# A change to a kernel

A Trainium2 kernel in raw Bass. Each change is traced through the code before it is run; then its result is given, and at the end why.

## The inputs

From the reference program:

~~~python
D_MODEL = 1024
BATCH = 1
SEQ = 512
DEPTH = 2
DEC_BATCH = 8
DEC_SEQ = 1
PAST_LEN = 4096
PAGE_SIZE = 128
N_EVEN = (DEPTH + 1) // 2
N_ODD = DEPTH // 2
D_A = D_MODEL // 2
D_B = D_MODEL // 2
N_HEADS = 8
HEAD_DIM = D_A // N_HEADS
N_KV_HEADS = 2
Q_PER_KV = N_HEADS // N_KV_HEADS
IDX_HEADS = 8
IDX_DIM = 64
TOPK_MAX = 256
Q_BLOCK = 128
N_BUCKETS = 32
REL_MAX_EXACT = N_BUCKETS // 2
REL_MAX_DIST = 128
RG_BLOCKS = 8
RG_BLOCK = D_B // RG_BLOCKS
RG_CONV = 4
RG_C = 8.0
D_C = D_MODEL
CHUNK = 128
C_GROUPS = 8
C_GROUP_DIM = D_C // C_GROUPS
D_FF = 256 * ((8 * D_MODEL // 3 + 255) // 256)
FFN_CONV = 3
EPS = 1e-6
AB_SPLITS = (N_HEADS * HEAD_DIM, N_KV_HEADS * HEAD_DIM, N_KV_HEADS * HEAD_DIM,
             IDX_HEADS * IDX_DIM, IDX_DIM, IDX_HEADS, D_B, D_B)
P_AB = sum(AB_SPLITS)
kernel_name = 'hybrid_dsa_rglru_gmlp_step'
~~~

The reference program's inputs, by name, type and shape:

~~~text
x_prompt: float32 [1, 512, 1024]
x_sample: float32 [8, 1, 1024]
cache_k: float32 [1, 320, 128, 2, 64]
cache_v: float32 [1, 320, 128, 2, 64]
cache_idx_k: float32 [1, 320, 128, 64]
state_rglru_h: float32 [1, 8, 512]
state_rglru_conv: float32 [1, 8, 3, 512]
state_ffn_conv: float32 [2, 8, 2, 2816]
page_table: int32 [8, 32]
norm_mix: float32 [2, 1024]
norm_ffn: float32 [2, 1024]
norm_final: float32 [1024]
rel_bias: float32 [32, 8]
w_in_ab: float32 [1, 1024, 2376]
w_out_ab: float32 [1, 1024, 1024]
rg_conv_w: float32 [1, 4, 512]
rg_conv_b: float32 [1, 512]
rg_wa: float32 [1, 8, 64, 64]
rg_ba: float32 [1, 512]
rg_wx: float32 [1, 8, 64, 64]
rg_bx: float32 [1, 512]
rg_lambda: float32 [1, 512]
w_in_c: float32 [1, 1024, 2048]
b_in_c: float32 [1, 2048]
sgu_norm: float32 [1, 1024]
sgu_w: float32 [1, 8, 128, 128]
sgu_b: float32 [1, 8, 128]
w_out_c: float32 [1, 1024, 1024]
ffn_w_up: float32 [2, 1024, 5632]
ffn_conv_w: float32 [2, 3, 2816]
ffn_conv_b: float32 [2, 2816]
ffn_w_down: float32 [2, 2816, 1024]
~~~

## The kernel

This version passes the check below. Parts that the changes do not touch are left out, as marked.

~~~python
import math
from contextlib import ExitStack
import numpy as np
import concourse.bass as bass
from concourse import mybir
ACT = mybir.ActivationFunctionType
ALU = mybir.AluOpType
AX = mybir.AxisListType
F32 = mybir.dt.float32
F32R = mybir.dt.float32r
BF16 = mybir.dt.bfloat16
I32 = mybir.dt.int32
P = 128
D = 1024
KT_D = D // P
SEQ, DEC = 512, 8
T = SEQ + DEC
# ... lines 18 to 22 left out
STAGES = [("in_ab", 10, 1), ("out_ab", 4, 1), ("up0", NF, 1), ("down0", 4, 3),
          ("in_c", 8, 1), ("out_c", 4, 1), ("up1", NF, 1), ("down1", 4, 3)]
S0, G0 = {}, {}
_s = _g = 0
for _n, _groups, _per in STAGES:
    S0[_n], G0[_n] = _s, _g
# ... lines 29 to 43 left out
def vec_columns():
    at, out = 0, {}
    for name, n in (("norm_mix", 16), ("norm_ffn", 16), ("norm_final", 8), ("b_in", 16), ("sgu_norm", 8),
# ... lines 47 to 52 left out
VC, NVEC = vec_columns()
class Chain:
    def __init__(self, eng, sem):
        self.eng, self.sem, self.base, self.n = eng, sem, 0, 0
# ... lines 57 to 67 left out
def build_step(nc, ins, outs):
# ... lines 69 to 71 left out
    with ExitStack() as ctx:
        sem = lambda name: ctx.enter_context(nc.semaphore(name))
        base = 16512
        limit = nc.sbuf_usable_end
        def at(name, shape, dt, offset):
            size = int(np.prod(shape[1:])) * (2 if dt == BF16 else 4)
            assert offset % 32 == 0 and offset + size <= limit, (name, offset, size, limit)
            return nc.alloc_sbuf_tensor_at(name, shape, dt, offset=offset)
# ... lines 80 to 86 left out
        res = at("res", [P, KT_D, T], F32, o_res)
        xh = at("xh", [P, KT_D, T], F32R, o_xn)
        xl = at("xl", [P, KT_D, T], F32R, o_xn + KT_D * T * 4)
# ... lines 90 to 97 left out
        xn = [at(f"xn{i}", [P, T], F32, o_tmp + 8320 + 2080 * i) for i in range(3)]
# ... lines 99 to 105 left out
        vecs = at("vecs", [P, NVEC], F32, o_const + 1024)
# ... lines 107 to 114 left out
        o_relu = o
# ... lines 116 to 152 left out
        ikt = [at(f"ikt{i}", [P, 4, P], F32, o_tmp + 2048 * i) for i in range(4)]
        kv = at("kv", [P, 4, 4, 2 * P], F32, o_ik)
        mrow = at("mrow", [P, DEC * 8], F32, o_relu + 7232)
        kst = at("kst", [P, DEC, 2 * P], F32, o_h)
        wor = at("wor", [P, 4, 4, 256], F32, o_h + 8192)
        qpad = at("qpad", [P, DEC * P + P], F32, o_ik - 5120)
# ... lines 159 to 164 stand in the diff
        sq1 = at("sq1", [P, 2, T], F32, o_gg + 4160)
        hot_b = at("hot_b", [P, 16, 32], F32, o_qi)
        hott = at("hott", [P, 2, NK], F32, o_qi + 2048)
        pickb = [at(f"pickb{n}", [P, P * (n + 1)], BF16, o_qi + 4128 + P * n * (n + 1)) for n in range(NCH)]
        identb = at("identb", [P, P], BF16, o_qi + 4128 + P * 20)
        o = o_tmp
# ... lines 171 to 219 left out
        lg = [at(f"lg{i}", [P, SEQ], F32, o_relu + 2048 * i) for i in range(2)]
        pr = [at(f"pr{i}", [P, SEQ], F32, o_relu + 4096 + 2048 * i) for i in range(2)]
# ... lines 222 to 244 left out
        xn_done, x_hi, x_lo = sem("xn_done"), sem("x_hi"), sem("x_lo")
# ... lines 246 to 276 left out
        kv_in = [sem(f"kv_landed{q}") for q in range(4)]
        hot_done, hot_mm, hot_ev, kt_mm, kt_ev = (sem("hot_done"), sem("hot_mm"), sem("hot_ev"), sem("kt_mm"),
                                                  sem("kt_ev"))
        qpad_done, last_done, sl_mm, smin_done, sexp_done = (sem("qpad_done"), sem("last_done"), sem("sl_mm"),
                                                             sem("smin_done"), sem("sexp_done"))
        diag_done, st_mm, st_ev, pv_mm = (sem("diag_done"), sem("st_mm"), sem("st_ev"), sem("pv_mm"))
        half_added, d_wor, late_mm, late_done, at64_done = (sem("half_added"), sem("d_wor"), sem("late_mm"),
# ... lines 284 to 289 stand in the diff
                                                         sem("e_done"), sem("sqrt_done"))
        ix_done, u_done, hs_done, rg_done = (sem("ix_done"), sem("u_done"), sem("hs_done"),
                                                       sem("rg_done"))
        vn_tr, vn_ev = sem("vn_tr"), sem("vn_ev")
        qk_done, lg_done, p_done, pt_mm, pt_ev, ao_done, at_tr, at_ev = (
            sem("qk_done"), sem("lg_done"), sem("p_done"), sem("pt_mm"), sem("pt_ev"),
            sem("ao_done"), sem("at_tr"), sem("at_ev"))
# ... lines 297 to 304 left out
        def norm_tile(n):
            return {0: rstd0, 3: xn[0]}.get(n, rstd)
        block = ctx.enter_context(nc.Block())
        col = lambda name, n: vecs[:, VC[name] + n:VC[name] + n + 1]
# ... lines 309 to 311 left out
        LAST_READ = {"out_ab": (S0["up0"], 0), "in_c": (S0["out_c"], 7), "out_c": (S0["up1"], 14 + 21)}
        FILL = {"in_ab": 0, "out_ab": 1, "up0": 2, "in_c": 3, "out_c": 4, "up1": 5}
# ... lines 314 to 339 left out
        def _(sp):
            sp.dma_start(vecs[:], vec).then_inc(d_vec, 16)
# ... lines 342 to 345 left out
            for g in range(4):
                sp.dma_start(res[:, 2 * g:2 * g + 2, :], x_t[:, 2 * g:2 * g + 2, :]).then_inc(d_x[g], 16)
# ... lines 348 to 353 left out
            for s in range(2, 10):
# ... lines 355 to 357 left out
                if s == 3:
                    sp.wait_ge(f_ev, 2)
                    for h in range(2):
                        sp.dma_start(bass.AP(scratch.ap().tensor, h * 8 * 640, [[2 * 8 * 640, 4], [640, 8], [1, 640]]),
                                     fneg[4 * h:4 * h + 4, :].rearrange("p (a c) -> p a c", a=1).broadcast_to((4, 8, 640)))\
# ... lines 363 to 404 left out
            sp.wait_ge(late_done, 1)
# ... lines 406 to 426 left out
            load_loop(16, S0["down0"] - 16)
            load_down(S0["down0"])
# ... lines 429 to 432 left out
            load_loop(S0["in_c"], 8 + 4 + NF)
            load_down(S0["down1"])
# ... lines 435 to 443 left out
        def _(act):
            ch = Chain(act, astep)
            def split(s, slot, n=8):
                act.wait_ge(landed[slot], 16 * (s // 2 + 1) if isinstance(s, int) else s)
                act.activation(w_h[slot][:, 0:n, :], w_raw[slot][:, 0:n, :], ACT.Copy).then_inc(w_hi, 1)
            def squares(n, g, done):
# ... lines 450 to 453 left out
                return act.activation(dst[:], res[:, 2 * g:2 * g + 2, :], ACT.Square).then_inc(done, 1)
# ... lines 455 to 459 left out
            def fill_high(fill, k, source, ready, value):
                act.wait_ge(ready, value)
                act.activation(xh[:, k, :], source, ACT.Copy).then_inc(x_hi, 1)
            split(0, 0)
            act.wait_ge(d_vec, 16)
            for k in range(KT_D):
                act.wait_ge(d_x[k // 2], 16)
                act.activation(xh[:, k, :], res[:, k, :], ACT.Copy, scale=col("norm_mix", k)).then_inc(x_hi, 1)
            act.wait_ge(f_mm, 1)
            act.activation(fneg[:, 0:512], ps[0:8, 4, :], ACT.Copy, scale=-1.0).then_inc(f_ev, 1)
            act.activation(fneg[:, 512:640], ps[0:8, 5, 0:128], ACT.Copy, scale=-1.0).then_inc(f_ev, 1)
# ... lines 471 to 484 left out
            def evac_unit(u):
# ... lines 486 to 488 left out
                act.activation(flat(ikt[u % 4][:]), ps[:, 4 + u % 2, :], ACT.Copy).then_inc(ev_a, 1)
# ... lines 490 to 521 left out
            for n in range(8):
                w, j = n % 2, n // 2
                act.wait_ge(gate_mm, n + 1)
                act.activation(halves((rr if w == 0 else ii)[:, j, :]), ps[:, 3 + 2 * (n % 2):5 + 2 * (n % 2), 0:HT],
                               ACT.Sigmoid, bias=col("rg_ba" if w == 0 else "rg_bx", j)).then_inc(sig_done, 1)
# ... lines 527 to 550 left out
            def p_turned(i):
# ... lines 552 to 555 left out
                act.activation(ptt[i % 2][:, 0:nk], ps[:, 4 + i % 2, 0:nk], ACT.Copy).then_inc(pt_ev, 1)
            def p_outs(blk):
                act.wait_ge(at_tr, blk + 1)
                act.activation(xh[:, 4:8, blk * P:(blk + 1) * P], ps[:, 3 + 3 * (blk % 2), :].rearrange("p (j c) -> p j c", j=4),
                               ACT.Copy).then_inc(at_hi, 1)
                if blk == NCH - 1:
                    act.wait_ge(at_hi, NCH)
                    act.activation(nmin[:, 0:1], nmin[:, 0:1], ACT.Copy).then_inc(x_hi, 4)
# ... lines 564 to 577 left out
            def keys_turned(q):
                act.wait_ge(kt_mm, q + 1)
                act.activation(kst[:, 4 * (q // 2):4 * (q // 2) + 4, P * (q % 2):P * (q % 2) + P],
                               ps[:, 4 + q % 2, :].rearrange("p (s c) -> p s c", s=4), ACT.Copy).then_inc(kt_ev, 1)
            def weights_turned(n):
                act.wait_ge(st_mm, n + 1)
                act.activation(pts[:, 2 * n:2 * n + 2, :], ps[:, 5, 2 * n * P:2 * (n + 1) * P].rearrange("p (h c) -> p h c", h=2),
                               ACT.Copy).then_inc(st_ev, 1)
# ... lines 586 to 590 left out
            def hot_turned():
                act.wait_ge(hot_mm, 1)
                act.activation(hott[:, :, 0:2 * P], ps[:, 6, :].rearrange("p (n c) -> p n c", n=2), ACT.Copy).then_inc(hot_ev, 1)
# ... lines 594 to 597 left out
            def x_tile_free(stage, k):
                if k == 7:
                    act.wait_ge(slab_done, LAST_READ[stage][0])
                else:
                    act.wait_ge(x_read, LAST_READ[stage][1] + k + 1)
            def fill_scaled(norm, fill, tiles, stage=None):
                for k in tiles:
                    if stage is not None:
                        x_tile_free(stage, k)
                    fill_high(fill, k, xn[k % 3][:], xn_done, 8 * (norm - 1 if norm < 3 else norm - 2) + k + 1)
            def group_squares(name, norm, g):
                act.wait_ge(b_free, G0[name] + g + 1)
                if g >= 2:
                    act.wait_ge(acc_done, 3 * norm + g - 1)
                squares(norm, g, a_free)
            def out_stage(name, norm, fill):
                for g in range(3):
                    split_next(S0[name] + g)
                    group_squares(name, norm, g)
                fill_scaled(norm, fill, range(6), name)
                group_squares(name, norm, 3)
                fill_scaled(norm, fill, (6, 7), name)
                split_next(S0[name] + 3)
                norm_root(norm)
            def up_stage(layer):
                name = f"up{layer}"
                with act.Fori(0, NF // 2) as i:
                    for r in range(2):
                        s = S0[name] + r + i * 2
                        f = layer * NF + r + i * 2
                        act.wait_ge(slab_done, s + 1)
                        act.wait_ge(landed[r], 16 * ((S0[name] + 2) // 2 + 1) + i * 16)
                        act.activation(w_h[r][:], w_raw[r][:], ACT.Copy).then_inc(w_hi, 1)
# ... lines 631 to 633 left out
                        act.activation(hh[:, bass.ds(i * 2 + r, 1), :].rearrange("p a t -> p (a t)"), hf[r][:],
                                       ACT.Copy).then_inc(h_hi, 1)
            def down_stage(layer, norm):
                name = f"down{layer}"
                for q in range(12):
                    if q < 11:
                        split_next(S0[name] + q, 6 if q % 3 == 0 else 8)
                    if q % 3 == 2:
                        group_squares(name, norm, q // 3)
                        if layer == 0:
                            fill_scaled(norm, FILL["in_c"], (2 * (q // 3), 2 * (q // 3) + 1))
                split_next(S0[name] + 11)
                norm_root(norm)
            split_next(10)
            act.wait_ge(x_lo, 12)
            group_squares("out_ab", 1, 0)
# ... lines 650 to 653 left out
            group_squares("out_ab", 1, 1)
            sample_exp(0)
            keys_turned(2)
            keys_turned(3)
            weights_turned(0)
            split_next(12)
# ... lines 660 to 666 stand in the diff
            norm_root(1)
            act.wait_ge(d_out, 16 * 2)
            act.wait_ge(d_kvi, 48)
            up_stage(0)
            down_stage(0, 2)
            act.dma_start(wm[:], sgu_w).then_inc(d_sgu, 16)
# ... lines 673 to 675 left out
            def turned(half):
                for k in range(KT_D):
                    if turned_in(k) == half:
                        act.wait_ge(vtr, k + 1)
                        act.activation(vnat[:, k, :], ps[:, 4 + k % 2, :], ACT.Copy).then_inc(vev, 1)
            for g in range(8):
                dst, j = (vtc, 2 * g) if g < 4 else (ut, 2 * g - 8)
                bcol = (8 + j) if g < 4 else j
                if g < 4:
                    split_next(S0["in_c"] + g)
                turned(2 * g)
                act.wait_ge(a_free, G0["in_c"] + g + 1)
                act.activation(dst[:, j, :], dst[:, j, :], ACT.Gelu_apprx_tanh, bias=col("b_in", bcol)).then_inc(gelu_b, 1)
# ... lines 689 to 691 left out
                if 4 <= g < 7:
                    split_next(S0["in_c"] + g)
                if g == 7:
                    for k in range(6):
                        x_tile_free("in_c", k)
                        fill_high(4, k, ut[:, k, :], z_done, k + 1)
                act.wait_ge(b_free, G0["in_c"] + g + 1)
                act.activation(dst[:, j + 1, :], dst[:, j + 1, :], ACT.Gelu_apprx_tanh,
                               bias=col("b_in", bcol + 1)).then_inc(gelu_b, 1)
# ... lines 701 to 705 left out
            for k in range(6, KT_D):
                x_tile_free("in_c", k)
                fill_high(4, k, ut[:, k, :], z_done, k + 1)
            split_next(S0["in_c"] + 7)
            act.wait_ge(vnorm, 8)
            act.dma_start(cv_o, vtc[:, :, SEQ:T]).then_inc(d_out, 16)
            out_stage("out_c", 4, FILL["up1"])
            act.wait_ge(d_out, 16 * 3)
            up_stage(1)
            for q in range(11):
                split_next(S0["down1"] + q, 6 if q % 3 == 0 else 8)
                if q % 3 == 2:
                    group_squares("down1", 5, q // 3)
            for t in range(2):
                act.wait_ge(last_add, t + 1)
                act.activation(last_sq[:, t, :], res[:, 6 + t, :], ACT.Square).then_inc(last_sqs, 1)
            act.wait_ge(stat_mm, 6)
            act.activation(token_rs[0:104, 0:5], ps[0:104, 0:5, 0], ACT.Sqrt, scale=1.0 / D, bias=epsc[0:104])\
                .then_inc(root_in, 1)
# ... lines 725 to 731 stand in the diff
                        pe.wait_ge(x_wait[0], x_wait[1] + k0 + k + 1)
                    if middle is not None and k == 4:
                        middle()
                    for t in range(2):
                        if t1_free is not None and k == 0 and t == 1:
                            pe.wait_ge(b_free, t1_free)
                        wh = w_h[slot][:, k, t * P:(t + 1) * P]
                        wl = w_l[slot][:, k, t * P:(t + 1) * P]
                        out = [ps[:, 4 * parity + 2 * t + h, 0:HT] for h in range(2)]
# ... lines 741 to 746 stand in the diff
                            ins = pe.matmul(out[h], wl, hi[h], start=False, stop=(last and k == nk - 1))
                    if read is not None and k < 7:
                        ins.then_inc(read, 1)
                ins.then_inc(slab_done, 1)
            def free(g):
                pe.wait_ge(a_free, g - 1)
# ... lines 753 to 839 left out
            def by_tiles(s, a_ready, b_ready, beside, g, x_wait=None):
                slot = s % 2
                pe.wait_ge(w_lo, s + 1)
                for t in range(2):
                    if g >= 1:
                        pe.wait_ge(a_free if t == 0 else b_free, a_ready if t == 0 else b_ready)
                    for k in range(8):
                        if x_wait is not None and t == 0:
                            pe.wait_ge(x_wait, k + 1)
                        wh = w_h[slot][:, k, t * P:(t + 1) * P]
                        wl = w_l[slot][:, k, t * P:(t + 1) * P]
                        for h in range(2):
                            out = ps[:, 2 * t + h, 0:HT]
                            pe.matmul(out, wh, xh[:, k, h * HT:(h + 1) * HT], start=(k == 0), stop=False)
                            pe.matmul(out, wh, xl[:, k, h * HT:(h + 1) * HT], start=False, stop=False)
                        for h in range(2):
                            ins = pe.matmul(ps[:, 2 * t + h, 0:HT], wl, xh[:, k, h * HT:(h + 1) * HT], start=False,
# ... lines 857 to 859 left out
                        elif t == 1 and s == S0["in_c"] + 7:
                            ins.then_inc(x_read, 1)
                        beside(g, 8 * t + k)
            for g in range(10):
                by_tiles(g, g, g, beside, g, x_lo if g == 0 else None)
# ... lines 865 to 1012 left out
            def sample_rows(tiles):
                pe.wait_ge(at64_done, 1)
                pe.wait_ge(d_wor, 64)
                for k in tiles:
                    for j in range(4):
                        ins = pe.matmul(ps[:, 4, P + 8 * k:P + 8 * k + 8], wor[:, k // 2, j, (k % 2) * P:(k % 2 + 1) * P],
                                        at64[:, j, :], start=(j == 0), stop=(j == 3))
                ins.then_inc(late_mm, 1)
            def beside_out(g, step):
# ... lines 1022 to 1049 left out
                if n == 45:
                    weights_turn(0)
                if n == 46:
                    sample_logits(1)
                if n == 47:
                    sample_values(0)
                if n == 51:
# ... lines 1057 to 1064 stand in the diff
                order = [(t, k) for t in range(2) for k in range(8)]
                if g == 0:
                    order = [(t, k) for t in range(2) for k in range(4)]
                    order += [(0, 4), (1, 4), (0, 5), (1, 5), (0, 6), (0, 7), (1, 6), (1, 7)]
                for step, (t, k) in enumerate(order):
                    if k == 0 and g == 0:
                        pe.wait_ge(lg_done, 32)
                        pe.wait_ge(at_ev, NCH - 1)
                    elif k == 0 and t == 0:
                        pe.wait_ge(half_added, g)
                    elif k == 0:
                        pe.wait_ge(b_free, s)
                    if g == 0:
                        pe.wait_ge(x_lo, 8 + k + 1)
                    wh = w_h[slot][:, k, t * P:(t + 1) * P]
                    wl = w_l[slot][:, k, t * P:(t + 1) * P]
                    for h in range(2):
                        out = ps[:, 2 * t + h, 0:HT]
                        pe.matmul(out, wh, xh[:, k, h * HT:(h + 1) * HT], start=(k == 0), stop=False)
                        pe.matmul(out, wh, xl[:, k, h * HT:(h + 1) * HT], start=False, stop=False)
                    for h in range(2):
                        ins = pe.matmul(ps[:, 2 * t + h, 0:HT], wl, xh[:, k, h * HT:(h + 1) * HT], start=False, stop=(k == 7))
                    if k == 7:
                        ins.then_inc(half_done if t == 0 else slab_done, 1)
                    elif t == 1 and g == 3:
                        ins.then_inc(x_read, 1)
                    beside_out(g, step)
            p_work(32)
# ... lines 1093 to 1103 stand in the diff
                use_slab(1, 1, S0[name] + 1, True, True, xh, xl)
            def out_stage(name):
                pe.wait_ge(a_free, G0[name])
                with pe.Fori(0, 2) as i:
                    for r in range(2):
                        free(G0[name] + r + i * 2)
                        use_slab(r, r, S0[name] + r + i * 2, True, True, xh, xl,
                                     x_wait=(x_lo, 8 * FILL[name]) if r == 0 else None,
# ... lines 1112 to 1118 stand in the diff
                        use_slab(r, r, S0[name] + 2 + r + i * 2, True, True, xh, xl)
            def down_stage(layer):
                name = f"down{layer}"
                with pe.Fori(0, 2) as i:
                    for r in range(6):
                        q = r % 3
                        if q == 0:
                            free(G0[name] + r // 3 + i * 2)
                        use_slab(r % 2, r // 3, S0[name] + r + i * 6, q == 0, q == 2, hh, hl,
                                 k0=8 * q, nk=6 if q == 2 else 8, x_wait=(h_lo, NF * layer) if r < 3 else None)
            up_stage(0, 1)
            down_stage(0)
            first_slabs("in_c", 2)
            with pe.Fori(0, 1) as i:
                for r in range(2):
                    free(G0["in_c"] + 2 + r + i * 2)
                    use_slab(r, r, S0["in_c"] + 2 + r + i * 2, True, True, xh, xl)
            def beside_u(g, step):
                if g == 4 and step == 9:
                    stats(3, (acc_done, 12), (a_free, G0["in_c"] + 4), (b_free, G0["in_c"] + 4))
# ... lines 1139 to 1158 left out
            for g in range(4, 8):
                ready = G0["in_c"] + (g if g > 4 else 3)
                by_tiles(S0["in_c"] + g, ready, ready, beside_u, g)
# ... lines 1162 to 1165 left out
            def token_squares(src, ready, value, first, last):
                pe.wait_ge(ready, value)
# ... lines 1168 to 1172 left out
            pe.wait_ge(b_free, G0["down1"] + 3)
# ... lines 1174 to 1186 left out
        def _(dve):
            ch = Chain(dve, vstep)
            tt, ts, stt = dve.tensor_tensor, dve.tensor_scalar, dve.scalar_tensor_tensor
            def split(s, slot, n=8):
                dve.wait_ge(w_hi, s + 1)
                tt(w_l[slot][:, 0:n, :], w_raw[slot][:, 0:n, :], w_h[slot][:, 0:n, :].bitcast(F32),
                   ALU.subtract).then_inc(w_lo, 1)
            def add_squares(n, g, ready, value):
                dve.wait_ge(ready, value)
# ... lines 1196 to 1209 left out
            for k in range(KT_D):
                dve.wait_ge(x_hi, k + 1)
                stt(xl[:, k, :], res[:, k, :], col("norm_mix", k), xh[:, k, :].bitcast(F32), ALU.mult,
                    ALU.subtract).then_inc(x_lo, 1)
# ... lines 1214 to 1252 left out
            def topk_rounds(first, n):
                for q in range(first, first + n):
# ... lines 1255 to 1260 left out
                    if q % ROUNDS == ROUNDS - 1:
                        ts(pickb[blk][:], pick[blk][:], -3.2e38, BIG, ALU.is_ge, ALU.mult).then_inc(topk_done, 1)
            def accumulate(i):
# ... lines 1264 to 1267 left out
                if h == 0:
                    ts(pick[blk][:], r, w, None, ALU.mult).then_inc(score_acc, 1)
# ... lines 1270 to 1272 left out
            def sample_operands():
# ... lines 1274 to 1279 left out
                tt(mrow[0:8, :].rearrange("p (b h) -> p b h", h=8),
                   ident[0:8, 0:8].rearrange("p (a h) -> p a h", a=1).broadcast_to((8, DEC, 8)),
                   wit[0:8, SEQ:T].rearrange("p (b a) -> p b a", a=1).broadcast_to((8, DEC, 8)), ALU.mult).then_inc(wib_rhs, 1)
            def decay_constants():
                L = [lamt[:, n, :] for n in range(8)]
                lam = vecs[:, VC["rg_lam"]:VC["rg_lam"] + 4]
                stt(L[0], lam, -1.0, lam, ALU.mult, ALU.max).then_inc(sp_z, 1)
                dve.wait_ge(sp_e, 1)
                ts(L[2], L[1], 1.0, None, ALU.add).then_inc(sp_z, 1)
                dve.wait_ge(sp_z, 2)
                dve.wait_ge(sp_l, 1)
                ch.link(ts(L[4], L[2], -1.0, 1e-30, ALU.add, ALU.max))
# ... lines 1292 to 1296 left out
                ch.link(ts(L[5], lam, -1.0, 0.0, ALU.mult, ALU.max))
                ch.link(tt(L[4], L[4], L[5], ALU.add))
                ts(L[5], L[4], -16.0, None, ALU.mult)
                ts(L[6], L[4], 8.0, None, ALU.mult)
                ts(L[7], L[4], -8.0, None, ALU.mult).then_inc(sp_c, 1)
            def convolution():
# ... lines 1303 to 1306 left out
                for j in range(4):
                    for tap in range(4):
                        w = col("rg_w", 4 * tap + j)
                        for part in range(2):
                            dst = xc[:, j, 0:SEQ] if part == 0 else xc[:, j, SEQ:T]
                            src = xr[:, j, tap:tap + SEQ] if part == 0 else quads[:, j, :, tap]
                            if tap == 0:
                                ins = ts(dst, src, w, col("rg_b", j), ALU.mult, ALU.add)
# ... lines 1315 to 1320 left out
            def score(b):
                dve.wait_ge(sc_mm, b + 1)
                w = wib[:, b:b + 1, :].broadcast_to((P, NT, 8))
# ... lines 1324 to 1327 left out
            def page_columns():
                dve.wait_ge(d_const, 48)
                ts(pgi[:, 0, :], pg2[:], 4, None, ALU.logical_shift_right)
                ch.link(ts(pgi[:, 1, :], pg2[:], 15, None, ALU.bitwise_and))
                ch.link(dve.tensor_copy(pgf[:], pgi[:]))
                ts(pgc[:, 0, :], pgf[:, 0, :], float(16 * P), None, ALU.mult)
                ch.link(ts(pgc[:, 1, :], pgf[:, 1, :], float(P), None, ALU.mult))
            def page_terms_out():
                dve.tensor_copy(ptab[:, NK:NK + 1], col("chunk", 0))
                dve.tensor_copy(ptab[:, NK + 1:NK + 3], pgc[:, :, 0])
                tt(ptab[:, NK + 3:NK + 4], pgc[:, 0, 1:2], pgc[:, 0, 0:1], ALU.subtract)
                ch.link(tt(pgf[:, 0, 0:1], pgc[:, 1, 1:2], pgc[:, 1, 0:1], ALU.subtract))
                ts(ptab[:, NK + 4:NK + 5], pgf[:, 0, 0:1], float(-P), None, ALU.add).then_inc(page_terms, 1)
            rounds = {4: (0, 0, 3), 5: (4, 6, 2), 6: (4, 5, 2), 7: (4, 6, 3), 8: (0, 0, 2), 9: (4, 3, 0)}
            q = 0
            for g in range(10):
                if g < 9:
                    split(g + 1, (g + 1) % 2)
                if g == 0:
                    norm_scale(0)
                    dve.wait_ge(d_pt, 16)
                    ts(rows[:], pt[:], 4.0, col("row_mod4", 0), ALU.mult, ALU.add).then_inc(rows_done, 1)
# ... lines 1350 to 1400 left out
            for n in range(2):
                wide = qpad[:, 4 * P * n:4 * P * n + 640].rearrange("p (s c) -> p s c", c=160)
                for h in range(2):
                    part = slice(64 * h, 64 * h + 64)
                    ins = dve.tensor_copy(wide[part, :, 4 * h:4 * h + 4],
                                          qt[part, :, SEQ + 4 * n:SEQ + 4 * n + 4].rearrange("p j s -> p s j"))
            ins.then_inc(qpad_done, 1)
            def key_halves():
                bits = sc2[:].bitcast(I32)
                dve.wait_ge(d_sc2, 32)
                ch.link(ts(sc2[:], sc2[:], 0.0, None, ALU.add))
                ch.link(ts(i1[:], bits, 31, -2 ** 31, ALU.arith_shift_right, ALU.bitwise_or))
                ch.link(tt(i2[:], bits, i1[:], ALU.bitwise_xor))
                ch.link(ts(i1[:], i2[:], 16, 65535, ALU.logical_shift_right, ALU.bitwise_and))
                dve.tensor_copy(keys, i1[:])
                dve.tensor_copy(hi_k[:], i1[:])
                ch.link(ts(i2[:], i2[:], 65535, None, ALU.bitwise_and))
# ... lines 1418 to 1420 left out
            def compare(rnd):
# ... lines 1422 to 1424 left out
                stt(cmpb[:], keys, zero1 if k == 0 else bis_d[(rnd - 1) % 2], threshold(k).broadcast_to((P, NK)),
                    ALU.subtract, ALU.is_ge, accum_out=cntb[:, rnd % 2:rnd % 2 + 1]).then_inc(cmp_done, 1)
# ... lines 1427 to 1429 left out
            def decide(rnd):
                dve.wait_ge(cnt_mm, rnd + 1)
                ch.link(ts(bis_d[rnd % 2], counts[:, rnd % 2:rnd % 2 + 1], TOPK_S - 0.5, weight(rnd % 16), ALU.is_ge,
# ... lines 1433 to 1458 left out
            def p_divide(blk):
# ... lines 1460 to 1462 left out
                tt(ao[blk % 2][:].rearrange("p (h d) -> p h d", d=64),
                   ps[:, 3 + 3 * (blk % 2), :].rearrange("p (h d) -> p h d", d=64),
                   sumr[:, blk, :].rearrange("p (h a) -> p h a", a=1).broadcast_to((P, 8, 64)), ALU.mult).then_inc(ao_done, 1)
            def attention_low(blk):
                cols = slice(blk * P, (blk + 1) * P)
                dve.wait_ge(at_hi, blk + 1)
                return tt(xl[:, 4:8, cols], ps[:, 3 + 3 * (blk % 2), :].rearrange("p (j c) -> p j c", j=4),
                          xh[:, 4:8, cols].bitcast(F32), ALU.subtract).then_inc(at_ev, 1)
            dve.memset(xl[:, 4:8, SEQ:T].bitcast(F32), 0.0)
            dve.memset(xh[:, 4:8, SEQ:T].bitcast(F32), 0.0)
            key_halves()
            dve.wait_ge(blocks_b, 1)
            for rnd in range(32):
# ... lines 1476 to 1494 left out
                if rnd == 15:
                    found(t_hi, 0)
                    ch.link(ts(hi_k[:], hi_k[:], t_hi, 65536.0, ALU.subtract, ALU.mult))
                    ch.link(tt(keys, hi_k[:], lo_k[:], ALU.add))
            found(t_lo, 1)
            all_ones = ones[:, 0:1].broadcast_to((P, NK))
            ts(gt[:], keys, t_lo, 0.0, ALU.is_gt, ALU.add, accum_out=cntb[:, 2:3])
            ts(eq[:], keys, t_lo, 0.0, ALU.is_equal, ALU.add, accum_out=cntb[:, 3:4]).then_inc(sel_cnt, 1)
# ... lines 1503 to 1506 left out
            ch.link(ts(need, tied, -1.0, float(TOPK_S), ALU.mult, ALU.add))
# ... lines 1508 to 1511 left out
            for n in range(2):
                dve.tensor_copy(hott[:, n, 2 * P:NK], col("new0", 0))
            ts(last2[:, 0:1], eq[:, 2 * P:NK], BIG, None, ALU.mult)
            ts(last2[:, 1:2], eq[:, 2 * P:NK], -BIG, BIG, ALU.mult, ALU.add).then_inc(last_done, 1)
# ... lines 1516 to 1519 left out
            ts(base1, before_me, 0.0, None, ALU.add)
            ch.link(stt(row_end, before_me, 0.0, cntb[:, 4:5], ALU.add, ALU.add))
            ts(ptab[:, 0:NK], pre[:], base1, None, ALU.add)
            ch.link(ts(past_end[:], slots[:], row_end, None, ALU.is_ge))
            ch.link(stt(inrow[:], slots[:], base1, past_end[:], ALU.is_ge, ALU.subtract))
            for n in range(2):
                ts(inrow2[n][:], inrow[:], col("even", n), None, ALU.mult).then_inc(in_row, 1)
            def slot_row(i):
# ... lines 1528 to 1532 left out
                ts(cmpb[:], ps[:, bank, 0:NK], col("slot", h), 0.0, ALU.is_le, ALU.add, accum_out=loc[:, i:i + 1])
# ... lines 1534 to 1541 left out
            def hot_buckets():
                ch.link(tt(gpos[:], loc[:], gcol[:, :, 0], ALU.add))
                ch.link(tt(dge[:], gpos[:].rearrange("p (s a) -> p s a", a=1).broadcast_to((P, 16, 33)),
                           dthr.rearrange("p (a j) -> p a j", a=1).broadcast_to((P, 16, 33)), ALU.is_le))
                tt(hot_b[:], dge[:, :, 1:33], dge[:, :, 0:32], ALU.subtract).then_inc(hot_done, 1)
            def add_half(g, t):
                dve.wait_ge(half_done if t == 0 else slab_done, 10 + g + 1)
                for h in range(2):
                    r = res[:, 2 * g + t, h * HT:(h + 1) * HT]
                    ins = tt(r, ps[:, 2 * t + h, 0:HT], r, ALU.add)
                ins.then_inc(half_added if t == 0 else b_free, 1)
# ... lines 1553 to 1555 left out
            def sample_weights(n):
                dve.wait_ge(sexp_done, n + 1)
                ch.link(dve.reciprocal(s_rec[:, n:n + 1], s_sum[:, n:n + 1]))
                ts(pnew[:, n, :], headsel, pp[:, n, 2 * P:NK], s_rec[:, n:n + 1], ALU.mult, ALU.mult)
                ts(diag[:, n, :], ident[:], s_rec[:, n:n + 1], None, ALU.mult).then_inc(diag_done, 1)
            def add_group(name, g):
                dve.wait_ge(slab_done, S0[name] + (g + 1) * (3 if name[:4] == "down" else 1))
                for t in range(2):
                    for h in range(2):
                        r = res[:, 2 * g + t, h * HT:(h + 1) * HT]
# ... lines 1566 to 1570 left out
            def scaled(norm, fill, gains, tiles):
                for k in tiles:
                    if k >= 3:
                        dve.wait_ge(x_lo, 8 * fill + k - 2)
                    ts(xn[k % 3][:], res[:, k, :], col(gains[0], gains[1] + k), None, ALU.mult).then_inc(xn_done, 1)
            def out_stage(name, norm, fill, gains):
                for g in range(4):
                    add_group(name, g)
                    if g < 3:
                        split_next(S0[name] + g)
                    if g == 1:
                        dve.wait_ge(b_free, G0[name] + 2)
                        dve.wait_ge(x_lo, 8 * fill)
                        scaled(norm, fill, gains, (0, 1, 2))
                    if g == 3:
                        dve.wait_ge(b_free, G0[name] + 4)
                        scaled(norm, fill, gains, (6, 7))
                    if g >= 1:
                        add_squares(norm, g, a_free, G0[name] + g + 1)
                    if g == 2:
                        dve.wait_ge(b_free, G0[name] + 3)
                        scaled(norm, fill, gains, (3, 4, 5))
                split_next(S0[name] + 3)
                norm_scale(norm)
            def up_stage(layer):
                name = f"up{layer}"
                dve.wait_ge(d_st, 16 * (layer + 1))
                with dve.Fori(0, NF // 2) as i:
                    ch.enter(i, 4)
                    for r in range(2):
                        s = S0[name] + r + i * 2
                        g = G0[name] + r + i * 2
                        f = layer * NF + r + i * 2
                        dve.wait_ge(slab_done, s + 1)
                        dve.wait_ge(gbuf_free, f + 2 + 2 * layer)
# ... lines 1606 to 1613 left out
                        w = [vecs[:, bass.ds(VC["ffn_w"] + (3 * layer + tap) * NF + r + i * 2, 1)] for tap in range(3)]
                        bias = vecs[:, bass.ds(VC["ffn_b"] + layer * NF + r + i * 2, 1)]
                        n = GW - 2
                        ch.link(ts(t1[:], gbuf[r][:, 0:n], w[0], bias, ALU.mult, ALU.add))
# ... lines 1618 to 1625 left out
            def down_stage(layer, norm):
                name = f"down{layer}"
                for q in range(12):
                    g = q // 3
                    if q % 3 == 2:
                        add_group(name, g)
                    if q < 11:
                        split_next(S0[name] + q, 6 if q % 3 == 0 else 8)
                    if q % 3 == 2 and layer == 0:
                        dve.wait_ge(b_free, G0[name] + g + 1)
                        scaled(norm, FILL["in_c"], ("norm_mix", 8), (2 * g, 2 * g + 1))
                    if q % 3 == 2 and g >= 1:
# ... lines 1638 to 1643 stand in the diff
                ch.link(tt(o1[:], p64(ps[:, 4, 0:64]),
                           vt[:, SEQ:T].rearrange("p (b a) -> p b a", a=1).broadcast_to((P, DEC, 8)), ALU.mult))
                ch.link(tt(o1[:], o1[:], p64(ps[:, 4, 64:128]), ALU.add))
                for h in range(2):
# ... lines 1648 to 1658 stand in the diff
                dve.tensor_reduce(acc1[:, 0, SEQ:T], sqs[:].rearrange("p k b -> p b k"), AX.X, ALU.add)
                ch.link(dve.memset(acc1[:, 1, SEQ:T], 0.0))
            attention_low(NCH - 1)
            dve.wait_ge(at_ev, NCH)
            dve.wait_ge(x_lo, 12)
            dve.memset(epsc[:], EPS).then_inc(x_lo, 4)
            for i in range(9):
# ... lines 1666 to 1679 left out
            add_half(2, 0)
            add_half(2, 1)
            sample_least(1)
            sample_weights(1)
            split_next(12)
            add_squares(1, 2, a_free, 13)
# ... lines 1686 to 1695 stand in the diff
            scaled(1, FILL["up0"], ("norm_ffn", 0), range(5, KT_D))
            split_next(13)
            norm_scale(1)
            up_stage(0)
            down_stage(0, 2)
            def mix_add(half):
                for k in range(KT_D):
                    if mixed_in(k) == half:
                        dve.wait_ge(mix_mm, k + 1)
                        tt(vtc[:, k, 0:SEQ].rearrange("p (n t) -> p n t", n=NCH),
                           ps[:, 6 + k % 2, :].rearrange("p (n t) -> p n t", n=NCH),
                           sb_b[:, k:k + 1, :].broadcast_to((P, NCH, P)), ALU.add).then_inc(mix_ev, 1)
# ... lines 1708 to 1712 left out
            for g in range(8):
                dst, j = (vtc, 2 * g) if g < 4 else (ut, 2 * g - 8)
                for t in range(2):
# ... lines 1716 to 1718 left out
                    else:
                        dve.wait_ge(slab_done, S0["in_c"] + g + 1)
                    tt(halves(dst[:, j + t, :]), grp(g % 2 if g < 4 else 0, t), halves(rstd[:]), ALU.mult)\
                        .then_inc(a_free if t == 0 else b_free, 1)
                    if g == 4:
# ... lines 1724 to 1726 left out
                        for k in range(3) if t == 0 else range(3, KT_D):
                            stt(vtc[:, k, :], vtc[:, k, :], col("sgu_norm", k), norm_tile(3)[:], ALU.mult, ALU.mult).then_inc(vnorm, 1)
                    if g == 4 and t == 1:
                        dve.wait_ge(vnorm, 8)
                        dve.wait_ge(d_sgu, 64)
                        wide = lambda a: a[:].rearrange("p (k a) -> p k a", a=1).broadcast_to((P, KT_D, DEC))
                        ch.link(tt(zs[:], vtc[:, :, SEQ:T], wide(sw0), ALU.mult))
                        tt(zs[:], zs[:], wide(sb0), ALU.add).then_inc(zs_done, 1)
# ... lines 1735 to 1738 left out
                if g < 7:
                    split_next(S0["in_c"] + g)
# ... lines 1741 to 1750 left out
            split_next(S0["in_c"] + 7)
            out_stage("out_c", 4, FILL["up1"], ("norm_ffn", 8))
            up_stage(1)
            for q in range(11):
# ... lines 1755 to 1757 left out
                split_next(S0["down1"] + q, 6 if q % 3 == 0 else 8)
                if q % 3 == 2 and g >= 1:
                    add_squares(5, g, a_free, G0["down1"] + g + 1)
            dve.wait_ge(slab_done, NSLABS)
            for t in range(2):
                for h in range(2):
                    r = res[:, 6 + t, h * HT:(h + 1) * HT]
# ... lines 1765 to 1768 left out
            for c in range(5):
                ts(scaled_id[0:104, c, :], ident[0:104, 0:104], token_rs[0:104, c:c + 1], None, ALU.mult).then_inc(rs_id, 1)
            dve.wait_ge(rs_mm, 1)
            dve.wait_ge(last_add, 2)
            for k in range(KT_D):
                stt(halves(yt[:, k, :]), halves(res[:, k, :]), col("norm_final", k), ps[:, 6:8, 0:HT], ALU.mult, ALU.mult)\
# ... lines 1775 to 1783 stand in the diff
                                        in_offset=bass.IndirectOffsetOnAxis(ap=rows[:, b:b + 1], axis=0)).then_inc(s_[b % 2], 16)
            pool.memset(pick[0][:], 0.0).then_inc(pstep, 1)
            pool.memset(xr[:, :, 0:3], 0.0)
            pool.wait_ge(pstep, 1)
            pool.affine_select(out=pick[0][:], in_=pick[0][:], compare_op=ALU.is_ge, fill=BIG, base=0,
                               pattern=[[-1, P]], channel_multiplier=1).then_inc(causal, 1)
# ... lines 1790 to 1799 left out
            for blk in range(1, NCH):
                pool.wait_ge(score_acc, 8 * blk)
                part = pick[blk][:, blk * P:(blk + 1) * P]
                pool.affine_select(out=part, in_=part, compare_op=ALU.is_ge, fill=OUT, base=0,
# ... lines 1804 to 1821 left out
            pool.affine_select(out=sc[:, :, NT - 1], in_=sc[:, :, NT - 1], compare_op=ALU.is_ge, fill=OUT,
# ... lines 1823 to 1843 left out
            for k in range(4):
                fill_low(1, k, gg[:, k, :], None, 0)
            pool.wait_ge(at_tr, NCH)
            for q in range(4):
                pool.wait_ge(rows2_done, q + 1)
                for s4 in range(4):
                    i = 4 * q + s4
                    pool.indirect_dma_start(out=kv[:, q, s4, :], out_offset=None, in_=cache_kv,
# ... lines 1852 to 1858 stand in the diff
                if layer == 1:
                    pool.wait_ge(d_f0, 16)
                for r in range(2):
                    pool.memset(gbuf[r][:, 0:2], 0.0).then_inc(gbuf_free, 1)
                with pool.Fori(0, NF // 2) as i:
                    for r in range(2):
                        g = G0[f"up{layer}"] + r + i * 2
                        f = layer * NF + r + i * 2
# ... lines 1867 to 1877 left out
                        pool.tensor_tensor(one(hl, T), hf[r][:], one(hh, T).bitcast(F32), ALU.subtract).then_inc(h_lo, 1)
            up_stage(0, FILL["up0"], 1)
            for k in range(KT_D):
                fill_low(3, k, xn[k % 3][:], None, 0)
            pool.wait_ge(d_sgu, 64)
            pool.affine_select(out=wm[:], in_=wm[:], compare_op=ALU.is_ge, fill=0.0, base=0,
                               pattern=[[0, KT_D], [1, P]], channel_multiplier=-1).then_inc(wm_done, 1)
            for k in range(KT_D):
                fill_low(4, k, ut[:, k, :], None, 0)
            up_stage(1, FILL["up1"], 4)
# ... lines 1888 to 1912 left out
def kernel(**a):
# ... lines 1914 to 1938 left out
    cols = lambda t: t.reshape(-1, P).T
# ... lines 1940 to 1943 left out
    vec = np.concatenate([cols(a[n]) for n in ("norm_mix", "norm_ffn", "norm_final", "b_in_c", "sgu_norm", "rg_conv_w",
# ... lines 1945 to 1987 left out
~~~

## The check

Each version is built for the chip and then run in the instruction-level simulator with its race detector on. The run must end, and the outputs must be finite and agree with the reference within bounds. A version can fail by a data race, a semaphore race, a deadlock, NaN or inf, wrong values, a read of memory that it has not written, or a refusal by the build. The simulator fills memory that was never written with NaN and refuses most reads of bytes that still belong to an earlier tile.

## Change 1, to the kernel above

~~~diff
--- before.py
+++ after.py
@@ -159,6 +159,7 @@
         dge = at("dge", [P, 16, 33], F32, o_relu)
         at64 = at("at64", [P, 4, DEC], F32, o_relu + 2112)
         sqs = at("sqs", [P, 6, DEC], F32, o_relu + 2240)
+        xs = at("xs", [P, 5, DEC], F32, o_relu + 2432)
         pts = at("pts", [P, 4, P], F32, o_relu + 4160)
         slots = at("slots", [P, 2 * P], F32, o_qi + 6944)
         acc1 = at("acc1", [P, 2, T], F32, o_gg)
@@ -284,6 +285,7 @@
                                                              sem("late_done"), sem("at64_done"))
         at_hi = sem("at_hi")
         x_read = sem("x_read")
+        xs_lo = sem("xs_lo")
         conv_rg, wax0, gate_mm = sem("conv_rg"), sem("wax_zero"), sem("gate_mm")
         sp_e, sp_z, sp_l, sp_c = sem("sp_e"), sem("sp_z"), sem("sp_l"), sem("sp_c")
         sig_done, th_done, ex_done, e_done, sqrt_done = (sem("sig_done"), sem("th_done"), sem("ex_done"),
@@ -660,7 +662,12 @@
             sample_exp(1)
             group_squares("out_ab", 1, 2)
             weights_turned(1)
-            fill_scaled(1, FILL["up0"], range(5), "out_ab")
+            for k in range(5):
+                x_tile_free("out_ab", k)
+                act.wait_ge(xn_done, k + 1)
+                act.activation(xh[:, k, 0:SEQ], xn[k % 3][:, 0:SEQ], ACT.Copy).then_inc(x_hi, 1)
+            act.wait_ge(late_done, 2)
+            act.activation(xh[:, 0:5, SEQ:T], xs[:], ACT.Copy).then_inc(at64_done, 1)
             group_squares("out_ab", 1, 3)
             fill_scaled(1, FILL["up0"], range(5, KT_D), "out_ab")
             split_next(13)
@@ -725,7 +732,7 @@
         @block.tensor
         def _(pe):
             def use_slab(slot, parity, s, first, last, xhi, xlo, k0=0, nk=8, x_wait=None, middle=None, t1_free=None,
-                         read=None):
+                         read=None, h1_ready=None):
                 pe.wait_ge(w_lo, s + 1)
                 for k in range(nk):
                     if x_wait is not None:
@@ -741,6 +748,8 @@
                         hi = [xhi[:, k0 + k, h * HT:(h + 1) * HT] for h in range(2)]
                         lo = [xlo[:, k0 + k, h * HT:(h + 1) * HT] for h in range(2)]
                         for h in range(2):
+                            if h1_ready is not None and (k, t, h) == (0, 0, 1):
+                                pe.wait_ge(*h1_ready)
                             pe.matmul(out[h], wh, hi[h], start=(first and k == 0), stop=False)
                             pe.matmul(out[h], wh, lo[h], start=False, stop=False)
                         for h in range(2):
@@ -1057,8 +1066,10 @@
                     weights_turn(1)
                 if n == 53:
                     sample_values(1)
-                if 55 <= n < 59:
-                    sample_rows((2 * (n - 55), 2 * (n - 55) + 1))
+                if 55 <= n < 61:
+                    sample_rows((n - 55,))
+                if n == 61:
+                    sample_rows((6, 7))
             def out_tiles(g):
                 s, slot = S0["out_ab"] + g, g % 2
                 pe.wait_ge(w_lo, s + 1)
@@ -1093,11 +1104,10 @@
             for g in range(4):
                 out_tiles(g)
             pe.wait_ge(half_added, 4)
-            pe.wait_ge(late_done, 1)
-            def first_slabs(name, norm, t1_free=None):
+            def first_slabs(name, norm, t1_free=None, h1_ready=None):
                 g = G0[name]
                 free(g)
-                use_slab(0, 0, S0[name], True, True, xh, xl, x_wait=(x_lo, 8 * FILL[name]), t1_free=t1_free,
+                use_slab(0, 0, S0[name], True, True, xh, xl, x_wait=(x_lo, 8 * FILL[name]), t1_free=t1_free, h1_ready=h1_ready,
                          middle=lambda: stats(norm, (acc_done, 3 * norm + 3), (a_free, g), (b_free, g)))
                 free(g + 1)
                 pe.wait_ge(rms_done, norm + 1)
@@ -1112,7 +1122,7 @@
                                      t1_free=G0[name] if r == 0 else None, read=x_read)
             def up_stage(layer, norm):
                 name = f"up{layer}"
-                first_slabs(name, norm, G0["up0"] if layer == 0 else None)
+                first_slabs(name, norm, *((G0["up0"], (xs_lo, 1)) if layer == 0 else ()))
                 with pe.Fori(0, NF // 2 - 1) as i:
                     for r in range(2):
                         free(G0[name] + 2 + r + i * 2)
@@ -1638,6 +1648,10 @@
                         add_squares(norm, g, a_free, G0[name] + g + 1)
                 split_next(S0[name] + 11)
                 norm_scale(norm)
+            def prompt_scaled(k):
+                if k >= 3:
+                    dve.wait_ge(x_lo, 8 * FILL["up0"] + k - 2)
+                ts(xn[k % 3][:, 0:SEQ], res[:, k, 0:SEQ], col("norm_ffn", k), None, ALU.mult).then_inc(xn_done, 1)
             def sample_rows():
                 p64 = lambda a: a.rearrange("p (b h) -> p b h", h=8)
                 dve.wait_ge(pv_mm, 1)
@@ -1648,11 +1662,17 @@
                     ins = dve.tensor_copy(at64[64 * h:64 * h + 64], o1[64 * h:64 * h + 64, :, 4 * h:4 * h + 4]
                                           .rearrange("p b j -> p j b"))
                 ins.then_inc(at64_done, 1)
-                dve.wait_ge(late_mm, 4)
+            def sample_sums():
+                dve.wait_ge(late_mm, 8)
                 dve.wait_ge(a_free, G0["out_ab"] + 3)
                 tt(res[:, :, SEQ:T], ps[:, 4, P:P + 64].rearrange("p (k b) -> p k b", b=DEC), res[:, :, SEQ:T], ALU.add)\
                     .then_inc(late_done, 1)
                 dve.wait_ge(late_done, 1)
+                wide = vecs[:, VC["norm_ffn"]:VC["norm_ffn"] + 5].rearrange("p (k a) -> p k a", a=1).broadcast_to((P, 5, DEC))
+                tt(xs[:], res[:, 0:5, SEQ:T], wide, ALU.mult).then_inc(late_done, 1)
+                sample_squares()
+                dve.wait_ge(at64_done, 2)
+                tt(xl[:, 0:5, SEQ:T], xs[:], xh[:, 0:5, SEQ:T].bitcast(F32), ALU.subtract).then_inc(xs_lo, 1)
             def sample_squares():
                 dve.wait_ge(acc_done, 5)
                 ch.link(tt(sqs[:], res[:, 0:6, SEQ:T], res[:, 0:6, SEQ:T], ALU.mult))
@@ -1686,10 +1706,12 @@
             sample_rows()
             dve.wait_ge(x_lo, 16)
             dve.wait_ge(b_free, 13)
-            scaled(1, FILL["up0"], ("norm_ffn", 0), (0, 1, 2))
-            sample_squares()
+            for k in range(3):
+                prompt_scaled(k)
             add_half(3, 0)
-            scaled(1, FILL["up0"], ("norm_ffn", 0), (3, 4))
+            for k in (3, 4):
+                prompt_scaled(k)
+            sample_sums()
             add_half(3, 1)
             dve.wait_ge(b_free, 14)
             add_squares(1, 3, a_free, 14)
@@ -1775,9 +1797,10 @@
                     .then_inc(y_done, 1)
         @block.gpsimd
         def _(pool):
-            def fill_low(fill, k, source, ready, value):
+            def fill_low(fill, k, source, ready, value, cols=T):
                 pool.wait_ge(x_hi, 8 * fill + k + 1)
-                pool.tensor_tensor(xl[:, k, :], source, xh[:, k, :].bitcast(F32), ALU.subtract).then_inc(x_lo, 1)
+                pool.tensor_tensor(xl[:, k, 0:cols], source[:, 0:cols], xh[:, k, 0:cols].bitcast(F32), ALU.subtract)\
+                    .then_inc(x_lo, 1)
             def gather(dst, cache, b, s_):
                 n = cache.shape[-1]
                 pool.indirect_dma_start(out=dst[b % 2][:], out_offset=None, in_=cache,
@@ -1852,7 +1875,7 @@
                                             in_offset=bass.IndirectOffsetOnAxis(ap=row2[:, i:i + 1], axis=0)).then_inc(kv_in[q], 16)
             def up_stage(layer, fill, norm):
                 for k in range(KT_D):
-                    fill_low(fill, k, xn[k % 3][:], None, 0)
+                    fill_low(fill, k, xn[k % 3][:], None, 0, SEQ if layer == 0 and k < 5 else T)
                 pool.wait_ge(stat_mm, norm + 1)
                 pool.wait_ge(d_st, 16 * (layer + 1))
                 pool.wait_ge(d_out, 16 * 2)
~~~

### Trace

1. The diff, hunk by hunk.
 - Adds `xs`, [P,5,8] F32 at `o_relu + 2432`.
 - Adds semaphore `xs_lo`.
 - ACT: high parts of tiles 0..4 of the up0 fill cover only columns 0:SEQ. After `late_done` 2, one copy writes `xh[:, 0:5, SEQ:T]` from `xs` and increments `at64_done`.
 - PE `use_slab`: new `h1_ready` wait before the first h=1 matmul.
 - PE `beside_out`: the `sample_rows` schedule changes from n = 55..58 with two tiles each to n = 55..60 with one tile each, and n = 61 with two.
 - PE: `late_done` wait removed; `first_slabs` gets `h1_ready=(xs_lo, 1)` for layer 0.
 - DVE: adds `prompt_scaled`; splits `sample_sums` off `sample_rows`, with `late_mm` wait 4 becoming 8, plus `xs`, the squares and the low parts of the sample columns.
 - DVE call order: `prompt_scaled` 0..2, `add_half(3, 0)`, `prompt_scaled` 3, 4, `sample_sums`, `add_half(3, 1)`.
 - Pool: `fill_low` takes `cols`, SEQ for layer 0 and k < 5.

2. Space for `xs`. `dge` takes 16·33·4 = 2112 bytes from `o_relu`. `at64` takes 4·8·4 = 128, so 2112..2240. `sqs` takes 6·8·4 = 192, so 2240..2432. `xs` takes 5·8·4 = 160, so 2432..2592. The offset divides by 32 (76·32), and `pts` begins at 4160. `lg[1]` covers 2048..4096, but out_ab on PE starts after `pe.wait_ge(lg_done, 32)`, and `xs` is written after products of out_ab. That `lg_done` wait precedes the `late_mm` increments. Reads of `lg` by the softmax come before the attention outputs that feed `at_ev`, which PE also awaits. No clash is visible.

3. Could the second use of `at64_done` be a semaphore race? The DVE increments it first, in `sample_rows`. PE waits for 1 in each `sample_rows` call. ACT's increment follows `late_done` 2, which follows the DVE's `late_mm` wait, so the value 1 can only come from the DVE. The DVE's wait for 2 needs both. Values are ordered.

4. Does the half-split gate on PE cover the sample columns? HT is T/2 = 260, so h=0 covers 0..259 and h=1 covers 260..519, which holds 512..519. The first h=1 matmul is at (k, t, h) = (0, 0, 1), and `pe.wait_ge(*h1_ready)` stands directly before it. Later matmuls are behind it in PE order. `xs_lo` follows the DVE subtraction, which follows ACT's copy through `at64_done` 2, so both `xh` and `xl` are covered. The removed `late_done` wait is thereby implied as well.

5. Is old data in `xh`/`xl` columns 512..519 still being read when it is replaced? ACT passes `x_tile_free("out_ab", k)` for k = 0..4, that is `x_read` 1..5, incremented on PE at g == 3, t == 1. Its sample copy is later on the same queue. The DVE's `xl` write waits for that copy. Pool writes only 0:SEQ of these tiles. Disjoint and ordered.

6. The `late_mm` count. In PE `sample_rows(tiles)` the increment `ins.then_inc(late_mm, 1)` stands after the `for k in tiles` loop, at that loop's indentation, so it fires once per call, whatever the number of tiles.
 - Before: n = 55, 56, 57, 58 gave 4 calls with tiles (0,1), (2,3), (4,5), (6,7); `late_mm` ended at 4, and the DVE waited for 4.
 - After: n = 55 gives tile 0 and value 1; n = 57 gives tile 2 and value 3; n = 60 gives tile 5 and value 6; n = 61 gives tiles 6 and 7 and value 7.
 All eight tiles are computed, but the semaphore ends at 7.

7. Does something else supply the eighth increment? The DVE line is `dve.wait_ge(late_mm, 8)`. Another increment in omitted lines would have let the old wait for 4 pass before tiles 6 and 7 were multiplied, if it came earlier. No printed line has one. The definition of n is left out; the other branches (n == 45, 46, 47, 51, 53) suggest one pass over 4·16 steps, each n once. Repeated values of n would also repeat `weights_turn` and `sample_logits`. The `sample_rows` calls of the DVE, inside `block.vector`, are a different function and increment `at64_done`, not `late_mm`. The count therefore stands at 7 against 8.

8. Consequences on DVE, ACT, SP and PE.
 - DVE stops in `sample_sums` at `late_mm` 8, after `add_half(3, 0)`. `half_added` has reached 4. `late_done`, `xs_lo` and `add_half(3, 1)`'s `b_free` 14 never come.
 - ACT passes the five prompt copies at most and stops at `act.wait_ge(late_done, 2)`.
 - SP stops at `sp.wait_ge(late_done, 1)`.
 - PE finishes its four `out_tiles`, passes `half_added` 4, and enters `first_slabs("up0", ...)`. Even with `x_lo` 17 it meets `xs_lo` 1 at the first h=1 matmul, and nothing will supply it. PE has no further `sample_rows` call anywhere, so no later instruction can raise `late_mm`.
 The stall needs no particular timing.

9. Could the stall be pre-empted by a race earlier? The new single-tile calls write bank 4 columns 128 + 8k. The DVE's reads of `ps[:, 4, 0:128]` in its `sample_rows` precede `at64_done` 1, which every PE call awaits. Each tile opens with `start=(j == 0)` and closes before the next starts, so clearing the bank's written bits, as the Trainium skill's PSUM page describes for a first matmul, leaves the finished tiles' data in place. The read of these columns is behind the wait that never passes.

10. Could `prompt_scaled` race before that? For k = 3 it waits `x_lo` 8·2 + 1 = 17, after pool has read `xn[0]` for tile 0, and k = 4 waits 18. Pool reaches tile 0 after `x_hi` 17, which follows ACT's copy; ACT waits `xn_done` k + 1, equal to the old formula at norm 1. Tile reuse is guarded. `res[:, k, 0:SEQ]` for k < 5 was completed by groups 0..2 under `b_free` 13, and the later sample add touches only SEQ:T.

11. New operands: `xs` is read by ACT as [P,5,8] against a matching slice of `xh`; the `wide` gain is a [P,5] slice broadcast to [P,5,8] in SBUF. The DVE, ACT and pool forms are the kinds already used. `fill_low` slices `source[:, 0:cols]`, a 2-D source in every printed call. No refusal is apparent.

12. Weighing. The memory regions, tile guards and the half-slab gate close. What remains is the count: seven increments against a wait for eight, certain on every schedule. The forecast is that the DVE waits for ever on `late_mm` and that ACT, SP and PE stop behind it. The remaining doubt lies in the omitted lines around n.

Verdict before the run: it deadlocks (chance of passing: 4 in 100).

### Result

The version deadlocked.

~~~text
DeadlockException: Deadlock detected!
simulate(): machine quiescent with 44 timeline(s) still parked — deadlock:
  core 0 I-1054: parked on SemWait { wait: SyncWait { sync_type: semaphore, id: 211, ant_name: Some("late_done"), wait_mode: sem_ge_imm, wait_value: Some(2), wait_reg: None }, receive_overhead_ns: 8 }
  core 0 I-305: parked on SemWait { wait: SyncWait { sync_type: semaphore, id: 211, ant_name: Some("late_done"), wait_mode: sem_ge_imm, wait_value: Some(1), wait_reg: None }, receive_overhead_ns: 0 }
  core 0 I-3980: parked on SemWait { wait: SyncWait { sync_type: semaphore, id: 215, ant_name: Some("xs_lo"), wait_mode: sem_ge_imm, wait_value: Some(1), wait_reg: None }, receive_overhead_ns: 29 }
~~~

## Trying a fix

Step 6 found it: `late_mm` ends at 7, so `late_done` 2, `late_done` 1 and `xs_lo` 1 never come. The wait must be 7, which includes tiles 6 and 7. The moved sample add also needs `half_added` 4, since `add_half(3, 0)` now writes tile 6 before it.

~~~diff
--- before.py
+++ after.py
@@ -1664,5 +1664,6 @@
                 ins.then_inc(at64_done, 1)
             def sample_sums():
-                dve.wait_ge(late_mm, 8)
+                dve.wait_ge(late_mm, 7)
+                dve.wait_ge(half_added, 4)
                 dve.wait_ge(a_free, G0["out_ab"] + 3)
                 tt(res[:, :, SEQ:T], ps[:, 4, P:P + 64].rearrange("p (k b) -> p k b", b=DEC), res[:, :, SEQ:T], ALU.add)\
~~~

Seven is the last count, reached only after tiles 6 and 7, so all eight sample tiles are complete. `half_added` 4 comes from the earlier `add_half(3, 0)`, so that wait cannot block, and it orders the write of `res` tile 6 before the sample add reads it; `a_free` 13 covers only tiles 0 to 5. What remains is a clash in left-out lines, such as the use of bank 4 or of the bytes of `xs`. Chance of passing: 85 in 100.

The patched version passed the check.

The run confirms that no further fault, in the bank 4 columns or the bytes of `xs`, stops the check; the patched version was not run on a chip. The wait for 7 cures the stall, and the change is kept whole. No run tested `half_added` 4 alone, so its need is argued from the code, not proven. It gives up any start of the sample add before `add_half(3, 0)` completes.

## Why change 1 failed

A wait for at least a count passes only if the increments reach it; a value above their total is never met. The rule comes from the code: `ins.then_inc(late_mm, 1)` counts calls, not tiles. Before the change, four calls met a wait for 4. A chip would hang too; the Trainium skill's page on debugging hangs lists unsatisfiable semaphore waits as a cause.

The sample add used to run before `add_half(3, 0)`, so `a_free` 13 was enough.

The trace in hindsight. The forecast was right, by the true cause, in steps 6 and 7. The printed messages name `late_done` and `xs_lo` but not `late_mm`; the deadlock together with the patch that passed settles step 7's doubt about n, whose definition is left out; "4·16 steps" was an inference. Step 2's order of the softmax reads of `lg` also rests on left-out lines. The trace missed a second point: step 10 covers tiles below 5, and step 12 says "What remains is the count", yet `add_half(3, 0)` now precedes the sample add into `res` tile 6 with no completion wait. The patched version adds one, `half_added` 4.

To carry over. When calls that raise a semaphore are regrouped, count the increments per call rather than the items handled, and compare with every wait. When an in-place add moves behind another write on the same engine, check for a wait on that write's completion.
